# A change to a kernel

A Trainium2 kernel in raw Bass. Each change is traced through the code before it is run; then its result is given, and at the end why.

## The inputs

From the reference program:

~~~python
D_MODEL = 1024
BATCH = 1
SEQ = 256
DEPTH = 4
N_MIXERS = 3
BLOCK = 128
N_BUCKETS = 32
MAX_DISTANCE = 128
N_BIAS_CH = 16
DA_HEADS = 8
DA_QK_DIM = 64
DA_V_DIM = 2 * DA_QK_DIM
SB_HEADS = 16
SB_DIM = D_MODEL // SB_HEADS
SW_Q_HEADS = 16
SW_KV_HEADS = 4
SW_DIM = 64
SW_WINDOW = 128
D_FF = 2752
CONV_W = 3
EPS = 1e-6
NEG = -1e30
N_A = (DEPTH + 2) // 3
N_B = (DEPTH + 1) // 3
N_C = DEPTH // 3
DEPTH_2 = 1
PLE_DIM = 256
D_POOL = 512
POOL_WINDOWS = (2, 4, 8, 16)
N_POOL_GROUPS = len(POOL_WINDOWS)
POOL_GROUP = D_POOL // N_POOL_GROUPS
D_ATTN = D_MODEL - D_POOL
N_HEADS = 8
HEAD_DIM = D_ATTN // N_HEADS
MOBA_BLOCK = 256
MOBA_TOPK = 3
Q_CHUNK = 32
NUM_BUCKETS = 32
D_FF_2 = 2816
CONV_WIDTH = 3
D_IN = D_POOL + 3 * D_ATTN
_drawn_inputs = setup_inputs
def setup_inputs(seed=0):
    out = dict(first_inputs(seed))
    for name, value in second_inputs(seed + 1).items():
        if name != "x":
            out[name + "_2"] = value
    return out
def setup_inputs(seed=0):
    import zlib
    import numpy as np
    out = dict(_drawn_inputs(seed))
    spreads = {}
    factors = {'sw_sinks': 4.085, 'conv_b_2': 5.066}
    for name, (base, spread) in spreads.items():
        noise = np.random.default_rng([zlib.crc32(name.encode()), seed]).standard_normal(out[name].shape)
        drawn = base * np.exp(spread * noise) if base else spread * noise
        out[name] = __import__('jax').numpy.asarray(drawn.astype(out[name].dtype))
    for name, factor in factors.items():
        out[name] = (out[name] * factor).astype(out[name].dtype)
    return out
~~~

## The kernel

This version passes the check below. Parts that the changes do not touch are left out, as marked.

~~~python
from contextlib import ExitStack
import numpy as np
import concourse.bass as bass
import concourse.mybir as mybir
from concourse.alu_op_type import AluOpType as ALU
F32 = mybir.dt.float32
F32R = mybir.dt.float32r
ACT = mybir.ActivationFunctionType
P = 128
S = 256
QB = 128
D = 1024
DT = D // P
FT = 22
RING = 3
# ... lines 16 to 33 left out
        ("sb", 12), ("wo", 4), ("up", FT), ("down", DT),
        ("sw", 6), ("wo", 4), ("up", FT), ("down", DT),
        ("da", 12), ("wo", 4), ("up", FT), ("down", DT),
        ("mix", 9), ("wo", 4), ("up", FT), ("down", DT),
        ("gate", 4)):
    STAGES.append((_kind, _at, _count))
    _at += _count
SLOTS = 5
# ... lines 42 to 48 stand in the diff
FIRST_WEIGHTS = {}
for _kind, _first, _count in STAGES:
    FIRST_WEIGHTS[_first] = len(WEIGHTS)
    if _kind == "down":
        WEIGHTS += [_first + (UNITS * _j + UNITS - 1) // FT for _j in range(DOWN)]
    else:
        WEIGHTS += ([_first] if _kind == "gate" else []) + [_first + _j for _j in range(_count)]
CHUNKS = len(WEIGHTS)
EXP_AND_LN = 6
WINDOWS = (2, 4, 8, 16)
POOL_STEPS = sum(w.bit_length() - 1 + 4 for w in WINDOWS[:-1])
HALF = P // 2
def lambda_init(layer):
    return 0.8 - 0.6 * float(np.exp(-0.3 * layer))
def build(nc, xT, w_std, params, consts, lam, onehot, tables, pT, out):
    ctx = ExitStack()
    with ctx:
        def sb(name, shape, dt=F32):
            return ctx.enter_context(nc.sbuf_tensor(name, shape, dt))
        def sem(name):
            return ctx.enter_context(nc.semaphore(name))
# ... lines 70 to 76 left out
        act_hi, act_lo = act_both[:, :, 0, :], act_both[:, :, 1, :]
# ... lines 78 to 96 left out
        u_sb = sb("u_sb", [P, 4, S])
# ... lines 98 to 104 left out
        mixed_hi, mixed_lo = act_hi[:, FT - DT:FT, :], act_lo[:, FT - DT:FT, :]
        mix_rstd = acc[:, S:2 * S]
        cgate, cval = tmp[:, 0:3, :], tmp[:, 3:6, :]
        banks = [ctx.enter_context(nc.psum_tensor(f"bank{b}", [P, 2 * S], F32)) for b in range(8)]
        pj = banks[0:3]
        val_bank = banks[3:6]
# ... lines 111 to 118 left out
        bank_free = sem("bank_free")
# ... lines 120 to 148 left out
        xg_done = sem("xg_done")
        raw_used = sem("raw_used")
        first_scaled = sem("first_scaled")
        hf_done = sem("hf_done")
        h_hi_done = sem("h_hi_done")
        h_lo_even = sem("h_lo_even")
        h_lo_odd = sem("h_lo_odd")
# ... lines 156 to 165 stand in the diff
        bias_in = [sem(f"bias_in{b}") for b in range(2)]
        scores_done = sem("scores_done")
        scores_taken = sem("scores_taken")
        dve_step = sem("dve_step")
        nmax_ready = sem("nmax_ready")
        sink_shift = sem("sink_shift")
        exp_done = sem("exp_done")
# ... lines 173 to 211 left out
        def param(name, k=0, width=1):
            at = PARAM[name] + k
            return par[:, bass.ds(at, width)] if not isinstance(at, int) else par[:, at:at + width]
        def gain_of(app, k):
            if app == 8:
                return both_gains[:, k:k + 1]
            if app > 8:
                return param("ffn_pre", k)
            return param(("attn_norm", "ffn_norm")[app % 2], app // 2 * DT + k)
        def is_wide(ffn, j):
# ... lines 222 to 227 stand in the diff
        def raw_count(app, k):
            return app * DT + k + 1
        def raw_engine(app, k):
            if app > 8:
                return int(k not in (1, 3, 5))
            return int(app == 0 or k >= 6 or (app % 2 and k % 2))
        def raw_lo_count(app, k):
            e = raw_engine(app, k)
            return sum(raw_engine(a, t) == e for a in range(app + 1) for t in range(DT if a < app else k + 1))
# ... lines 237 to 242 left out
        def slot_of(c0, k):
            return (c0 + k) % RING
# ... lines 245 to 300 left out
        def _(act):
# ... lines 302 to 311 left out
            def squares(name, j, source=None):
                (a, b), (to, end), n = sum_part(name, j)
# ... lines 314 to 316 left out
                if source is None:
                    source = x[:, a:b, :].rearrange("p a b -> p (a b)")
                if name == "down3":
                    act.activation(sq[:, n, S:2 * S], source, ACT.Square, scale=root_gain[:, a:a + 1])
                act.activation(sq[:, n, to:end], source, ACT.Square).then_inc(sq_ready, 1)
# ... lines 322 to 326 left out
            def rms(norm, to=rstd[:, :]):
                act.wait_ge(stat_done, norm + 1)
                chain(act.activation(to, ov[:, 0:S], ACT.Ln, bias=odd[:, 7:8], scale=1.0 / D))
                act.activation(to, to, ACT.Exp, scale=-0.5).then_inc(rstd_done, 1)
# ... lines 331 to 366 left out
            def mix_high(half, tile):
                act.wait_ge(pv_done, half + 1)
                act.copy(act_hi[:, tile, :], ov[:, 0:S]).then_inc(mix_hi, 1)
            def head_squares(half, d_half, slot):
                act.wait_ge(pv_done, half + 1)
                act.copy(u_sb[:, slot, :], ov[:, 0:S]).then_inc(head_out, 1)
                act.wait_ge(head_out, d_half + 1)
                act.activation(u_sb[:, 2 + slot, :], u_sb[:, slot, :], ACT.Square).then_inc(head_sq, 1)
            def head_rms(d_half, slot):
                act.wait_ge(head_stat, d_half + 1)
                source = ov[:, S:2 * S] if slot else sc[1][:, 0:S]
                act.activation(u_sb[:, 2 + slot, :], source, ACT.Ln, bias=odd[:, 7:8],
                               scale=1.0 / P).then_inc(head_rstd, 1)
                act.wait_ge(head_rstd, d_half * 2 + 1)
                act.activation(u_sb[:, 2 + slot, :], u_sb[:, 2 + slot, :], ACT.Exp, scale=-0.5)\
                   .then_inc(head_rstd, 1)
            def head_high(d_half, slot, tile):
                act.wait_ge(head_norm, d_half + 1)
                act.copy(act_hi[:, tile, :], u_sb[:, slot, :]).then_inc(mix_hi, 1)
            def evac_qk(c, slot, to):
                act.wait_ge(used, c + 1)
                act.mul(proj[:, 2 * to, :], pj[slot][:, 0:S], 0.125)
                act.copy(proj[:, 2 * to + 1, :], pj[slot][:, S:2 * S]).then_inc(bank_free, 1)
# ... lines 390 to 437 left out
            for kind, c0, n in STAGES:
                if kind in ("da", "sb", "sw", "mix"):
# ... lines 440 to 460 left out
                    if kind in ("da", "mix"):
# ... lines 462 to 464 left out
                        def group(i, more):
                            q, s, d, t = (i * 2 + half, i * 2 + s_half, i * 2 + d_half, i * 2 + first_tile)
                            at = i * RING + (g0 + RING)
                            if not more and not da:
                                for g in range(4):
# ... lines 470 to 473 left out
                                    bank = pj[slot_of(g0, g // 2 * 2)]
# ... lines 475 to 481 left out
                            if more and not da:
                                act.wait_ge(widest_sum, WINDOWS[-1].bit_length() + 1)
                                act.copy(act_hi[:, 16 + len(WINDOWS) - 1, :], acc[:, S:2 * S]).then_inc(widest_hi, 1)
# ... lines 485 to 534 left out
                    elif kind == "sb":
# ... lines 536 to 552 left out
                        def a_exps(b, slot):
                            act.wait_ge(cum_done, b + slot + 1)
                            bank = (sc, tp)[slot]
                            for m in range(2):
                                act.activation(probT[:, slot, m, :], bank[m][:, 0:CAUSAL], ACT.Exp)\
# ... lines 558 to 590 left out
                    else:
# ... lines 592 to 598 left out
                        act.copy(u_sb[:, 0:2, :].rearrange("p a b -> p (a b)"), pj[slot_of(c0, 1)][:, :])\
# ... lines 600 to 627 left out
                elif kind == "wo":
# ... lines 629 to 631 left out
                    last_bank = val_bank[slot_of(c0, 3)]
                    def squared(k):
# ... lines 634 to 645 left out
                        source = (last_bank[:, 0:S] if k == 4 else
                                  pj[slot_of(c0, k)][:, 0:(b - a) * S])
                        squares(name, k, source)
                        for t in range(a, b):
                            act.mul(mixed_hi[:, t, :], source[:, (t - a) * S:(t - a + 1) * S],
                                    mixed_gains[:, t:t + 1]).then_inc(mixed_high, 1)
                        for t in range(a, b):
                            done = act.mul(tmp[:, t, :], source[:, (t - a) * S:(t - a + 1) * S], param("mix_post", t))
                        if k != 3:
                            done.then_inc(bank_free, 1)
                    def raw(*tiles):
# ... lines 657 to 660 left out
                    raw(0, 1)
                    squared(1)
                    raw(2, 3)
# ... lines 664 to 666 left out
                    raw(4, 5)
                    if layer == 4:
                        squared(3)
                        raw(6)
                        squared(4)
                        raw(7)
# ... lines 673 to 678 left out
                    else:
                        squared(3)
                        raw(6)
                        squared(4)
                        raw(7)
# ... lines 684 to 687 left out
                elif kind == "up":
                    convs = 2 if ffn < 4 else 1
                    def half_step(j, c, slot):
# ... lines 691 to 693 left out
                        act.activation(cgate[:, slot, :], pj[slot][:, 0:S], ACT.Identity, bias=par[:, at + 3:at + 4],
# ... lines 695 to 697 left out
                        act.copy(cval[0:HALF, slot, :], cgate[HALF:P, slot, :])
                        act.activation(cgate[0:HALF, slot, :], cgate[0:HALF, slot, :], ACT.Silu).then_inc(gated, 1)
                    def step(j, c, slot, split):
                        if ffn < 4 and isinstance(j, int) and j == FT - 1:
                            half_step(j, c, slot)
                            return
                        n_ = j + ffn * FT
                        act.wait_ge(used, c + 1)
                        act.wait_ge(act_free, n_ + 1)
                        wide = is_wide(ffn, j)
                        if wide:
                            for bank, to in ((pj, cgate), (val_bank, cval)):
                                act.copy(to[:, slot, :], bank[slot][:, S:2 * S]).then_inc(half_out, 1)
                        for v in range(convs):
                            bank, to = ((pj, cgate), (val_bank, cval))[v]
                            at = j * 8 + (4 * v + PARAM["conv"] + ffn * FT * 8) if ffn < 4 else j * 4 + PARAM["conv2"]
# ... lines 714 to 723 stand in the diff
                                act.wait_ge(first_scaled, first_scaled_count(ffn, 2 * j + v))
                            act.activation(to[:, slot, :], source, ACT.Identity,
                                           bias=col(3), scale=col(2)).then_inc(conv_init, 1)
                        split()
                        act.wait_ge(conv_part, (j * 3 + (ffn * FT * 3 + 3)) if ffn < 4 else (j * 2 + (4 * FT * 3 + 2)))
                        act.activation(cgate[:, slot, :], cgate[:, slot, :],
                                       ACT.Silu if ffn < 4 else ACT.Gelu_apprx_tanh).then_inc(gated, 1)
# ... lines 731 to 735 left out
                elif kind == "down":
                    load_tables(EXP_AND_LN)
                    name = f"down{layer}"
                    if layer < 4:
                        act.wait_ge(act_free, RING + ffn * FT)
                        act.copy(act_hi[HALF:P, FT - 1, :], act_lo[0:HALF, FT - 1, :].bitcast(F32))\
                           .then_inc(stacked, 1)
                    for k in range(DT):
# ... lines 744 to 747 left out
                        else:
# ... lines 749 to 753 left out
                            if k == 2:
                                act.wait_ge(p_in, 16)
                                act.copy(h_hi[:, DT - 2:DT, :], u_sb[:, 0:2, :]).then_inc(p_hi, 1)
# ... lines 757 to 776 left out
        def _(dve):
# ... lines 778 to 789 left out
            def add_squares(name, j):
# ... lines 791 to 808 left out
                for k, (a, b) in enumerate(terms):
# ... lines 810 to 813 left out
                    else:
                        dve.tensor_tensor(total, a, b, ALU.add).then_inc(acc_done, 1)
            def normalise(app, norm, behind=None, every=False):
# ... lines 817 to 821 left out
                for k in range(DT):
                    dve.scalar_tensor_tensor(hf[:, k, :], x[:, k, :], gain_of(app, k), rstd[:, :],
                                             ALU.mult, ALU.mult).then_inc(hf_done, 1)
# ... lines 825 to 837 left out
            def raw_low(app, k):
                dve.wait_ge(raw_hi, raw_count(app, k))
                dve.scalar_tensor_tensor(h_lo[:, k, :], x[:, k, :], gain_of(app, k), h_hi[:, k, :].bitcast(F32),
                                         ALU.mult, ALU.subtract).then_inc(raw_lo[1], 1)
            def scaled_first(c, to, factors):
                dve.wait_ge(used, c + 1)
                for t, factor in enumerate(factors):
                    last = dve.scalar_tensor_tensor(to[:, t, :], pj[c % RING][:, t * S:t * S + S], factor,
                                                    rstd[:, :], ALU.mult, ALU.mult)
                last.then_inc(bank_free, 1)
            def take_scores(half, s_half, turn, slot, sink, banks=sc):
# ... lines 849 to 851 left out
                for m in range(2):
                    table = (act_hi, act_lo)[m]
                    for qb, (a, b, keys) in enumerate(((0, QB, QB), (QB, CAUSAL, S))):
                        n = 2 * m + qb
                        bias = table[:, 8 + slot, keys - 1::-1].bitcast(F32)
                        last = dve.tensor_tensor_reduce(prob[:, slot, m, a:b], banks[m][:, a:b],
                                                        bias, 1.0, NEG * 10,
                                                        ALU.add, ALU.max, small[:, slot, 0, n:n + 1])
                last.then_inc(scores_taken, 1)
                dve.wait_ge(scores_taken, s_half + 1)
                if sink is None:
                    dve.tensor_scalar(small[:, slot, 1, :], small[:, slot, 0, :], -1.0, None, ALU.mult)\
                       .then_inc(nmax_ready, 1)
                else:
# ... lines 866 to 870 left out
                    dve.tensor_scalar(small[:, slot, 1, :], small[:, slot, 0, :], -1.0, None, ALU.mult)\
# ... lines 872 to 874 left out
            def divide(s_half, slot, sink, base, lam_col=None):
# ... lines 876 to 882 left out
                if sink:
                    step(dve.tensor_tensor(small[:, slot, 2, :], small[:, slot, 2, :], small[:, slot, 4, :], ALU.add))
                step(dve.reciprocal(small[:, slot, 3, :], small[:, slot, 2, :]))
                spans = ((0, QB), (QB, CAUSAL))
                if lam_col is None:
                    for m in range(2):
                        for qb, (a, b) in enumerate(spans):
                            n = 2 * m + qb
                            last = dve.tensor_scalar(prob[:, slot, m, a:b], prob[:, slot, m, a:b],
                                                     small[:, slot, 3, n:n + 1], None, ALU.mult)
                else:
                    step(dve.tensor_scalar(small[:, slot, 4, 0:2], small[:, slot, 3, 2:4], lam_col, None, ALU.mult))
                    for qb, (a, b) in enumerate(spans):
                        ins = dve.tensor_scalar(prob[:, slot, 1, a:b], prob[:, slot, 1, a:b],
                                                small[:, slot, 4, qb:qb + 1], None, ALU.mult)
                    step(ins)
                    for qb, (a, b) in enumerate(spans):
                        last = dve.scalar_tensor_tensor(prob[:, slot, 0, a:b], prob[:, slot, 0, a:b],
                                                        small[:, slot, 3, qb:qb + 1], prob[:, slot, 1, a:b],
                                                        ALU.mult, ALU.add)
                last.then_inc(probs_done, 1)
                return done
            def add_normed(factor, signal, after):
                def scaled(k):
                    dve.tensor_tensor(tmp[:, k, :], tmp[:, k, :], factor, ALU.mult).then_inc(dve_step, 1)
                    steps[0] += 1
                scaled(0)
                for k in range(DT):
# ... lines 911 to 913 left out
                    dve.tensor_tensor(x[:, k, :], x[:, k, :], tmp[:, k, :], ALU.add).then_inc(signal, 1)
                    after(k)
            def mix_low(half, tile):
                dve.wait_ge(mix_hi, half + 1)
                dve.tensor_tensor(act_lo[:, tile, :], ov[:, 0:S], act_hi[:, tile, :].bitcast(F32),
                                  ALU.subtract).then_inc(mix_lo, 1)
            def head_normed(d_half, slot, da_layer):
                dve.wait_ge(head_rstd, d_half * 2 + 2)
                dve.scalar_tensor_tensor(u_sb[:, slot, :], u_sb[:, slot, :], odd[:, 4 + da_layer:5 + da_layer],
                                         u_sb[:, 2 + slot, :], ALU.mult, ALU.mult).then_inc(head_norm, 1)
            def head_low(half, slot, tile):
                dve.wait_ge(mix_hi, half + 1)
                dve.tensor_tensor(act_lo[:, tile, :], u_sb[:, slot, :], act_hi[:, tile, :].bitcast(F32),
# ... lines 927 to 957 left out
            dve.tensor_tensor(lam_prod[:, :], lam_sb[:, 0:4], lam_sb[:, 4:8], ALU.mult).then_inc(lam_dots, 1)
# ... lines 959 to 962 left out
            def first_layer(half, s_half):
                def scaled(*tiles):
                    for k in tiles:
                        dve.scalar_tensor_tensor(hf[:, k, :], x[:, k, :], gain_of(0, k), rstd[:, :],
                                                 ALU.mult, ALU.mult).then_inc(hf_done, 1)
# ... lines 968 to 980 left out
                for l in range(2):
                    dve.tensor_tensor(odd[:, 2 * l:2 * l + 1], odd[:, 2 * l + 1:2 * l + 2], odd[:, 2 * l:2 * l + 1],
                                      ALU.subtract).then_inc(dve_step, 1)
                    dve.tensor_scalar(odd[:, 4 + l:5 + l], param("subln", l), 1.0 - lambda_init(3 * l), None,
                                      ALU.mult).then_inc(dve_step, 1)
                    steps[0] += 2
                wait_step()
                for l in range(2):
                    dve.tensor_scalar(odd[:, 2 * l:2 * l + 1], odd[:, 2 * l:2 * l + 1], -lambda_init(3 * l), None,
                                      ALU.add).then_inc(dve_step, 1)
# ... lines 991 to 1002 left out
                for b in range(2):
                    dve.tensor_tensor_reduce(sq[:, 0, b * P:b * P + P], rstd[:, b * P:b * P + P], ident, 1.0, 0.0,
                                             ALU.mult, ALU.add, row_rstd[:, b:b + 1]).then_inc(row_rstd_done, 1)
# ... lines 1006 to 1018 left out
            for kind, c0, n in STAGES:
                if kind in ("da", "sb", "sw", "mix"):
# ... lines 1021 to 1031 left out
                    if kind == "mix":
# ... lines 1033 to 1036 left out
                        for k in range(DT):
                            last = dve.scalar_tensor_tensor(x[:, k, :], x[:, k, :], param("final_norm", k),
# ... lines 1039 to 1041 left out
                    if kind in ("da", "mix"):
# ... lines 1043 to 1047 left out
                        def widest_window():
# ... lines 1049 to 1063 left out
                            dve.scalar_tensor_tensor(src[:, 16:S], src[:, 16:S], 1.0 / w, u_sb[:, g, 16:S],
                                                     ALU.mult, ALU.subtract).then_inc(widest_sum, 1)
# ... lines 1066 to 1070 left out
                        def group(i, more):
# ... lines 1072 to 1075 left out
                            if not more and not da:
                                dve.wait_ge(pool_hi, 4)
                                for g in range(4):
                                    bank = pj[slot_of(g0, g // 2 * 2)]
                                    last = dve.scalar_tensor_tensor(act_lo[:, g, :], bank[:, g % 2 * S:g % 2 * S + S],
                                                                    param("pool_scale", g),
                                                                    act_hi[:, g, :].bitcast(F32),
                                                                    ALU.mult, ALU.subtract)
# ... lines 1084 to 1135 left out
                    elif kind == "sb":
                        def softplus(b, slot):
                            for m in range(2):
                                bank = (sc, tp)[slot]
                                dve.wait_ge(log_done, (b + slot) * 6 + m + 5)
                                dve.scalar_tensor_tensor(prob[:, slot, m, :], bank[m][:, 0:CAUSAL], 0.0,
                                                         prob[:, slot, m, :], ALU.max, ALU.add)\
# ... lines 1143 to 1193 left out
                elif kind == "wo":
# ... lines 1195 to 1197 left out
                    def added_to_x(k):
# ... lines 1199 to 1206 left out
                        bank = val_bank[slot_of(c0, 3)] if k == 4 else pj[slot_of(c0, k)]
                        dve.tensor_tensor(xk, bank[:, 0:(b - a) * S], xk, ALU.add)\
# ... lines 1209 to 1246 left out
                elif kind == "up":
                    def half_step(j, c, slot):
                        at = j * 8 + PARAM["conv"] + ffn * FT * 8
                        dve.wait_ge(conv_init, (j + ffn * FT) * 2 + 2)
                        dve.scalar_tensor_tensor(cgate[:, slot, 1:S], pj[slot][:, 0:S - 1], par[:, at + 1:at + 2],
                                                 cgate[:, slot, 1:S], ALU.mult, ALU.add).then_inc(conv_part, 3)
                        dve.wait_ge(conv_part, (j + ffn * FT) * 3 + 3)
                        dve.scalar_tensor_tensor(cgate[:, slot, 2:S], pj[slot][:, 0:S - 2], par[:, at:at + 1],
                                                 cgate[:, slot, 2:S], ALU.mult, ALU.add).then_inc(bank_free, 1)
                        split_to(weights_of(layer, c) + low_up(j))
                        dve.wait_ge(gated, j + ffn * FT + 1)
                        dve.tensor_tensor(cval[0:HALF, slot, :], cgate[0:HALF, slot, :], cval[0:HALF, slot, :],
                                          ALU.mult).then_inc(prod_done, 1)
                    def step(j, c, slot, split):
                        if ffn < 4 and isinstance(j, int) and j == FT - 1:
                            half_step(j, c, slot)
                            return
                        n_ = j + ffn * FT
                        convs = 2 if ffn < 4 else 1
# ... lines 1266 to 1268 left out
                        first = j < (2 if ffn < 4 else 1)
                        if first:
                            dve.wait_ge(used, c + 1)
                            if layer == 4:
                                for v, bank in enumerate((pj, val_bank)):
                                    dve.tensor_tensor(u_sb[:, v, :], bank[slot][:, S:2 * S], mix_rstd,
                                                      ALU.mult).then_inc(dve_step, 1)
                                for v, bank in enumerate((pj, val_bank)):
                                    dve.wait_ge(dve_step, steps[0] + v + 1)
                                    dve.tensor_tensor(u_sb[:, v, :], bank[slot][:, 0:S], u_sb[:, v, :],
                                                      ALU.add).then_inc(bank_free if v else dve_step, 1)
                                for v in range(2):
# ... lines 1281 to 1284 left out
                                    dve.tensor_tensor(u_sb[:, v, :], u_sb[:, v, :], rstd[:, :],
                                                      ALU.mult).then_inc(first_scaled, 1)
                                steps[0] += 3
                                dve.wait_ge(first_scaled, first_scaled_count(ffn, 1))
                            else:
                                for v, bank in enumerate((pj, val_bank)):
                                    dve.tensor_tensor(u_sb[:, 2 * j + v, :], bank[slot][:, 0:S], rstd[:, :],
                                                      ALU.mult).then_inc(first_scaled, 1)
                                split_to(weights_of(layer, c) + RING)
                        wide = is_wide(ffn, j)
# ... lines 1295 to 1304 stand in the diff
                                to[:, slot, lag:S], source(v)[:, 0:S - lag],
                                par[:, bass.ds(at + (4 * v + 2 - lag), 1)], to[:, slot, lag:S],
                                ALU.mult, ALU.add)
                        for v in range(convs):
                            dve.wait_ge(conv_init, init + (v + 1))
                            tap(v, 1).then_inc(conv_part, 1)
                        dve.wait_ge(conv_part, part + 1)
# ... lines 1312 to 1325 stand in the diff
                            if wide:
                                dve.wait_ge(bank_free, c + (RING + 1))
                            product = dve.tensor_tensor(cval[:, slot, :], source(1), cgate[:, slot, :], ALU.mult)
                            if first or wide:
                                product.then_inc(prod_done, 1)
                            else:
                                product.then_inc(bank_free, 1)
                                dve.wait_ge(bank_free, c + (RING + 1))
                                dve.memset(wait_mark[:, 0:1], 0.0).then_inc(prod_done, 1)
# ... lines 1335 to 1337 left out
                elif kind == "down":
                    name = f"down{layer}"
                    split_to(FIRST_WEIGHTS[c0] + AHEAD - 1)
                    for k in range(DT):
                        if layer < 4:
                            dve.wait_ge(used, c0 + k + 1)
                            dve.tensor_tensor(x[:, k, :], pj[slot_of(c0, k)][:, 0:S], x[:, k, :], ALU.add)\
                               .then_inc(x_main, 1)
                            dve.wait_ge(x_main, layer * DT + k + 1)
                            dve.tensor_tensor(x[:, k, :], pj[slot_of(c0, k)][:, S:2 * S], x[:, k, :], ALU.add)\
                               .then_inc(bank_free, 1)
                        else:
                            dve.wait_ge(half_out, WIDE_HALVES + k + 1)
                            dve.tensor_tensor(tmp[:, k, :], pj[slot_of(c0, k)][:, 0:S], tmp[:, k, :], ALU.add)\
# ... lines 1352 to 1356 left out
                        if layer == 4 and k == 3:
                            dve.wait_ge(p_hi, 1)
                            dve.tensor_tensor(h_lo[:, DT - 2:DT, :], u_sb[:, 0:2, :],
# ... lines 1360 to 1377 left out
                else:
                    for m, (a, b) in enumerate(OUT_TILES):
# ... lines 1380 to 1383 left out
                        dve.tensor_tensor(both, embedded[k][:, t * S:(t + b - a) * S], both, ALU.mult)\
                           .then_inc(bank_free, 1)
                        dve.wait_ge(bank_free, RING + c0 + m + 1)
                        dve.tensor_tensor(xk, xk, both, ALU.add).then_inc(out_ready, 1)
        @block.gpsimd
        def _(pool):
            def bias_dma(table, s, slot, pair, free=True):
                if free:
                    pool.wait_ge(scores_taken, s - 1)
                for m, to in enumerate((act_hi, act_lo)):
                    src = bass.AP(tensor=vec_dram, offset=pair * (2 * NVEC) + (table * 16 + m) * NVEC,
                                  ap=[[1, P], [1, S]])
                    pool.dma_start(to[:, 8 + slot, :].bitcast(F32), src).then_inc(bias_in[slot], 16)
# ... lines 1397 to 1402 left out
            def raw_low(app):
                for k in range(DT):
# ... lines 1405 to 1408 left out
                    pool.tensor_scalar(proj[:, k % 4, :], x[:, k, :], gain_of(app, k), None, ALU.mult)\
# ... lines 1410 to 1418 left out
            for t in range(2):
                pool.dma_start(u_sb[0:33, 2 * t:2 * t + 2, :].rearrange("p a b -> p (a b)")[:, 0:NVEC], onehot[t])\
# ... lines 1421 to 1424 left out
            for kind, c0, n in STAGES:
                if kind in ("da", "sw", "mix"):
# ... lines 1427 to 1439 left out
                    if kind == "mix":
                        pool.wait_ge(bank_free, RING + c0 + 2)
                        for g, w in enumerate(WINDOWS[:-1]):
                            src, k, at = u_sb[:, g, :], 1, 0
                            while k < w:
                                dst = sq[:, 0, at * S:at * S + S]
                                pool.tensor_copy(dst[:, 0:k], src[:, 0:k])
                                step(pool.tensor_tensor(dst[:, k:S], src[:, k:S], src[:, 0:S - k], ALU.add))
                                src, k, at = dst, 2 * k, 1 - at
                            dst = sq[:, 1, 0:S]
                            pool.tensor_tensor(dst[:, 0:16], src[:, 0:16], param("inv_count", 16 * g, 16), ALU.mult)
                            step(pool.tensor_scalar(dst[:, 16:S], src[:, 16:S], 1.0 / w, None, ALU.mult))
                            mean = sq[:, 1, S:2 * S]
                            step(pool.tensor_tensor(mean, dst, u_sb[:, g, :], ALU.subtract))
                            step(pool.tensor_copy(act_hi[:, 16 + g, :], mean))
                            step(pool.tensor_tensor(act_lo[:, 16 + g, :], mean,
                                                    act_hi[:, 16 + g, :].bitcast(F32), ALU.subtract))
                            if g in (1, 2):
                                bias_dma(table, s_half + g + 1, (g + 1) % 2, g + 1)
                    if kind == "da":
                        with pool.Fori(1, halves // 2) as i:
# ... lines 1461 to 1480 left out
                                pool.wait_ge(a_exp, i * 4 + (2 * slot + m + 1))
                                mask(probT, slot, m).then_inc(a_masked, 1)
                elif kind == "wo":
                    raw_low(app)
                    if layer < 4:
                        low_odd(app)
                    app += 1
# ... lines 1488 to 1504 stand in the diff
                    if layer == 4:
                        pool.dma_start(u_sb[:, 0:2, :], pT).then_inc(p_in, 16)
                    else:
                        raw_low(app)
                    layer += 1
        @block.tensor
        def _(pe):
            def product(dst, weights, moving, start=True, stop=True, shared=False):
                for k, ((wh, wl), (xh, xl)) in enumerate(zip(weights, moving)):
                    first, last = start and k == 0, stop and k == len(weights) - 1
                    pe.matmul(dst, wh, xh, start=first, stop=False, skip_group_check=shared)
# ... lines 1516 to 1518 left out
            def wide_product(bank, weights, moving, start, stop):
                for a in range(0, len(weights), 2):
                    tiles = range(a, min(a + 2, len(weights)))
                    for k in tiles:
                        pe.matmul(bank[:, 0:S], weights[k][1], moving[k][0], start=start and k == 0, stop=False,
                                  skip_group_check=True)
                    for k in tiles:
                        done = pe.matmul(bank[:, :], weights[k][0], moving[k][1], start=False,
# ... lines 1527 to 1539 left out
            def wide_outputs(slot, tile, bank):
                done = wide_product(bank, [w_tile(slot, k, 2 * P, tile * P) for k in range(DT)],
# ... lines 1542 to 1544 left out
            def first_outputs(app, sums, shared=True, raw=None, release=True):
                for k in range(DT):
                    if raw == "x" and k == 2:
                        pe.wait_ge(first_lo, 2)
                    if raw == "x" and k == 4:
                        bias_vectors()
                        pe.wait_ge(lo_ready, 1)
                    if raw == "second" and k == 4:
                        pe.wait_ge(lo_ready, 2)
                    if raw is None:
# ... lines 1555 to 1563 left out
                    if raw is None:
# ... lines 1565 to 1571 left out
                    if raw not in (None, "x", "second") and release and k < DT - 1:
                        done.then_inc(raw_used, 1)
                    if raw == "second":
# ... lines 1575 to 1579 left out
                    elif raw not in (None, "x", "raw") and k == (5 if raw == "down3" else {"d": 2, "w": 4}.get(raw[0], 5)):
                        statistic(raw)
                return done
            def pair(c, dsts, app, shared=True, raw=None, release=True):
                if raw == "x":
                    pe.wait_ge(first_lo, 1)
                    pe.wait_ge(bank_free, 1)
                elif raw == "second":
# ... lines 1588 to 1592 left out
                first_outputs(app, [(dst, lambda k, t=t: (w_tile(slot, k, 2 * P, t * P), h_tile(k), False))
                                    for t, dst in enumerate(dsts)], shared, raw, release).then_inc(used, 1)
            def project(c, slot, app=None, raw=None, release=True):
                if app is not None:
                    pair(c, (pj[slot][:, 0:S], pj[slot][:, S:2 * S]), app, raw=raw, release=release)
# ... lines 1598 to 1602 left out
            def project_part(c, tile, a, b):
                slot, bank = weight_slot(layer, c), pj[c % RING]
                if tile == 0 and a == 0:
                    chunk_ready(c)
                done = product(bank[:, tile * S:tile * S + S],
# ... lines 1608 to 1623 left out
            def out_part(c, slot, tile, a, b, dst=None, start=None):
# ... lines 1625 to 1628 left out
                done = product(pj[slot][:, tile * S:tile * S + S] if dst is None else dst,
                               [w_tile(weight_slot(layer, c), f, 2 * P, tile * P) for f in range(a, b)],
                               [(act_hi[:, f, :], act_lo[:, f, :]) for f in range(a, b)],
# ... lines 1632 to 1635 left out
            def project_tokens(c, blocks=(0, 1)):
                slot, bank = weight_slot(layer, c), pj[c % RING]
                for b in blocks:
                    for k in range(DT):
                        done = product(bank[:, b * S:(b + 1) * S], [h_tile(k, b * P, b * P + P)],
# ... lines 1641 to 1664 left out
            def two_parts(c, app):
                chunk_ready(c)
                slot, weights = slot_of(c, 0), weight_slot(layer, c)
                dsts = (pj[slot], val_bank[slot])
# ... lines 1669 to 1697 left out
            def scores(s_half, q_tile, k_tile, banks=None):
# ... lines 1699 to 1701 left out
                for m in range(2):
                    q = proj[64 * m:64 * m + 64, q_tile, :]
                    k = (u_sb[64 * m:64 * m + 64, -1 - k_tile, :] if k_tile < 0 else
# ... lines 1705 to 1714 left out
            def heads(half, slot, columns):
# ... lines 1716 to 1718 left out
                for m, a in enumerate(columns):
                    to = ov[n * m:n * m + n, :]
# ... lines 1721 to 1743 left out
            for kind, c0, n in STAGES:
                if kind in ("da", "mix"):
# ... lines 1746 to 1768 left out
                    def beside(i, more, k, part):
# ... lines 1770 to 1781 left out
                        elif k == 0:
                            bank = pj[slot_of(g0, (0, 2)[part])]
# ... lines 1784 to 1863 left out
                elif kind == "sb":
                    def sb_scores(b, slot):
                        bank = (sc, tp)[slot]
# ... lines 1867 to 2000 left out
                elif kind == "up":
                    def up(c, k):
# ... lines 2003 to 2008 left out
                        if is_wide(ffn, k):
                            wide_outputs(weights, 0, pj[slot])
                            wide_outputs(weights, 1, val_bank[slot]).then_inc(used, 1)
                            return
                        outputs(weights, 0, pj[slot][:, 0:S])
                        outputs(weights, 1, val_bank[slot][:, 0:S]).then_inc(used, 1)
# ... lines 2015 to 2028 left out
                elif kind == "down":
                    first = FIRST_WEIGHTS[c0]
# ... lines 2031 to 2033 left out
                    def down(f, a=0, b=FT):
                        pe.wait_ge(lo_ready, first + (f * FT + b - 1) // UNITS + 1)
                        if a == 0:
                            pe.wait_ge(bank_free, c0 + f + 1)
                        bank = pj[slot_of(c0, f)]
# ... lines 2039 to 2103 left out
def kernel(**inputs):
# ... lines 2105 to 2165 left out
    for name, source in (("mix_pre", "g_mix_pre_2"), ("mix_post", "g_mix_post_2"),
                         ("ffn_pre", "g_ffn_pre_2"), ("ffn_post", "g_ffn_post_2")):
# ... lines 2168 to 2177 left out
    rows = np.arange(P)
# ... lines 2179 to 2203 left out
~~~

## The check

Each version is built for the chip and then run in the instruction-level simulator with its race detector on. The run must end, and the outputs must be finite and agree with the reference within bounds. A version can fail by a data race, a semaphore race, a deadlock, NaN or inf, wrong values, a read of memory that it has not written, or a refusal by the build. The simulator fills memory that was never written with NaN and refuses most reads of bytes that still belong to an earlier tile.

## Change 1, to the kernel above

~~~diff
--- before.py
+++ after.py
@@ -42,7 +42,7 @@
 AHEAD = 5
 HIGH = 4
 RAW = 3
-WIDE_UP = (range(10, 20),) * 4 + (range(2, FT),)
+WIDE_UP = (range(3, FT - 1),) * 4 + (range(2, FT),)
 UNITS = STD // P
 DOWN = FT * DT // UNITS
 WEIGHTS = []
@@ -156,10 +156,10 @@
         conv_init = sem("conv_init")
         half_out = sem("half_out")
         half_added = sem("half_added")
-        wide_taps = sem("wide_taps")
         conv_part = sem("conv_part")
         gated = sem("gated")
         prod_done = sem("prod_done")
+        wide_product_done = sem("wide_product_done")
         act_hi_done = sem("act_hi_done")
         act_free = sem("act_free")
         stacked = sem("stacked")
@@ -222,6 +222,16 @@
             return j in WIDE_UP[ffn]
         def wide_count(ffn, j):
             return sum(len(WIDE_UP[f]) for f in range(ffn)) + j - WIDE_UP[ffn][0] + 1
+        def added_count(ffn, j, v):
+            if ffn < 4:
+                return wide_count(ffn, j) * 2 - 1 + v
+            return sum(len(r) for r in WIDE_UP[:4]) + wide_count(ffn, j)
+        def product_count(ffn, j):
+            layers = min(ffn, 4)
+            wide_ones = sum(len(WIDE_UP[f]) for f in range(layers))
+            if ffn < 4:
+                wide_ones += sum(k < j for k in WIDE_UP[ffn])
+            return ffn * FT + j + 1 - wide_ones
         WIDE_HALVES = 2 * sum(len(r) for r in WIDE_UP)
         def first_scaled_count(ffn, v):
             return 4 * ffn + v + 1
@@ -714,10 +724,11 @@
                             def col(k_):
                                 return par[:, bass.ds(at + k_, 1)]
                             raw = j < (2 if ffn < 4 else 1)
-                            source = u_sb[:, 2 * (j % 2) + v, :] if raw or wide else bank[slot][:, 0:S]
+                            summed = raw or (wide and ffn == 4)
+                            source = u_sb[:, 2 * (j % 2) + v, :] if summed else bank[slot][:, 0:S]
                             if wide:
-                                if v == 0:
-                                    act.wait_ge(half_added, wide_count(ffn, j))
+                                if v == 0 or ffn < 4:
+                                    act.wait_ge(half_added, added_count(ffn, j, v))
                                 else:
                                     act.wait_ge(bank_free, c + (RING + 1))
                             if raw:
@@ -1295,10 +1306,16 @@
                         if wide:
                             for v, (bank, to) in enumerate(((pj, cgate), (val_bank, cval))):
                                 dve.wait_ge(half_out, wide_count(ffn, j) * 2 - 1 + v)
-                                dve.tensor_tensor(u_sb[:, 2 * (j % 2) + v, :], bank[slot][:, 0:S], to[:, slot, :],
-                                                  ALU.add).then_inc(bank_free if v else half_added, 1)
+                                if ffn < 4:
+                                    dve.tensor_tensor(bank[slot][:, 0:S], bank[slot][:, 0:S], to[:, slot, :],
+                                                      ALU.add).then_inc(half_added, 1)
+                                else:
+                                    dve.tensor_tensor(u_sb[:, 2 * (j % 2) + v, :], bank[slot][:, 0:S], to[:, slot, :],
+                                                      ALU.add).then_inc(bank_free if v else half_added, 1)
                         def source(v):
-                            return u_sb[:, 2 * (j % 2) + v, :] if first or wide else (pj, val_bank)[v][slot][:, 0:S]
+                            if first or (wide and ffn == 4):
+                                return u_sb[:, 2 * (j % 2) + v, :]
+                            return (pj, val_bank)[v][slot][:, 0:S]
                         def tap(v, lag):
                             to = (cgate, cval)[v]
                             return dve.scalar_tensor_tensor(
@@ -1312,14 +1329,13 @@
                         tap(0, 2).then_inc(conv_part, 1)
                         if convs == 2:
                             dve.wait_ge(conv_part, part + 2)
-                            tap(1, 2).then_inc(wide_taps if wide else bank_free, 1)
+                            tap(1, 2).then_inc(bank_free, 1)
                         split()
+                        if convs == 2 and wide:
+                            return
                         dve.wait_ge(gated, n_ + 1)
                         if convs == 2:
-                            if wide:
-                                dve.wait_ge(wide_taps, wide_count(ffn, j))
-                            else:
-                                dve.wait_ge(bank_free, c + (RING + 1))
+                            dve.wait_ge(bank_free, c + (RING + 1))
                             dve.tensor_tensor(cval[:, slot, :], cgate[:, slot, :], cval[:, slot, :],
                                               ALU.mult).then_inc(prod_done, 1)
                         else:
@@ -1488,17 +1504,20 @@
                 elif kind == "up":
                     def split_act(j, c, slot):
                         n_ = j + ffn * FT
-                        pool.wait_ge(prod_done, n_ + 1)
-                        rows = slice(0, HALF if ffn < 4 and isinstance(j, int) and j == FT - 1 else P)
-                        pool.tensor_copy(act_hi[:, bass.ds(j, 1), :].squeeze(1) if not isinstance(j, int) else
-                                         act_hi[rows, j, :], cval[rows, slot, :]).then_inc(act_hi_done, 1)
+                        if ffn < 4 and is_wide(ffn, j):
+                            pool.wait_ge(gated, n_ + 1)
+                            pool.wait_ge(bank_free, c + (RING + 1))
+                            pool.tensor_tensor(cval[:, slot, :], cgate[:, slot, :], cval[:, slot, :],
+                                               ALU.mult).then_inc(wide_product_done, 1)
+                            pool.wait_ge(wide_product_done, wide_count(ffn, j))
+                        else:
+                            pool.wait_ge(prod_done, product_count(ffn, j))
+                        rows = slice(0, HALF if ffn < 4 and j == FT - 1 else P)
+                        pool.tensor_copy(act_hi[rows, j, :], cval[rows, slot, :]).then_inc(act_hi_done, 1)
                         pool.wait_ge(act_hi_done, n_ + 1)
                         pool.tensor_tensor(act_lo[rows, j, :], cval[rows, slot, :], act_hi[rows, j, :].bitcast(F32),
                                            ALU.subtract).then_inc(act_free, 1)
-                    with pool.Fori(0, n // RING) as i:
-                        for k in range(RING):
-                            split_act(i * RING + k, i * RING + (c0 + k), slot_of(c0, k))
-                    for j in range(n // RING * RING, n):
+                    for j in range(n):
                         split_act(j, c0 + j, slot_of(c0, j))
                     ffn += 1
                 elif kind == "down":
~~~

### Trace

1. Hunks in order.
- `WIDE_UP` for ffn 0-3 goes from 10..19 to 3..20 (18 tiles). ffn 4 stays 2..21 (20 tiles).
- Semaphore `wide_taps` goes and `wide_product_done` comes.
- `added_count` and `product_count` are new.
- ACT: for wide tiles in ffn<4, the conv source becomes `bank[slot][:, 0:S]`, with a `half_added` wait for each v.
- DVE: for ffn<4, the half sum is written in place in PSUM (`pj`, `val_bank`), both with `half_added`. `source` reads the bank, `tap(1, 2)` increments `bank_free`, and wide two-conv tiles return before the product.
- Pool: it multiplies `cgate` by `cval` for wide tiles in ffn<4. Other tiles wait `prod_done` at `product_count`. The `Fori` is unrolled.

2. `half_added` counts. For ffn 0, j=3, `wide_count` is 1, so the waits are 1 (v=0) and 2 (v=1), and DVE increments once per v. At j=20, `wide_count` is 18 and the waits are 35 and 36. For ffn 1, j=3, the count is 19 and the waits are 37 and 38. For ffn 4, four layers left 144 increments and each tile adds one (v=0; v=1 goes to `bank_free`). At j=2 the wait is 72 + (72+1) = 145, and at j=21 it is 72+92 = 164 against 144+20. The counts agree.

3. `half_out` counts. ACT increments twice per wide tile in every layer, and DVE waits `wide_count*2 - 1 + v`. `WIDE_HALVES` is 2*92 = 184, and the last tile of ffn 4 gives 92*2 = 184. The down stage of layer 4 continues from 185. Consistent.

4. `prod_done` counts. DVE increments for ffn 0 at j=0, 1, 2 and 21 (`half_step`). `product_count` gives 1, 2, 3, and at j=21 gives 22-18 = 4. ffn 1, j=0: 22+1-18 = 5. ffn 4, j=0: 88+1-72 = 17, after 16 increments; j=21 asks 38 = 16+22. ffn 4 has convs=1, so it never takes the new `return`. No starvation on the printed waits.

5. `bank_free` counts. Before, a wide tile gave one increment at the second add; now both adds use `half_added` and `tap(1, 2)` gives the one. There is still one per chunk, after the last bank read. Is every ACT bank read finished by then? `tap(v, 1)` waits `conv_init` at init+v+1, which ACT posts with its read of that bank. The S:2S copies are covered by `half_out`. PE's reuse of both banks is therefore ordered.

6. In-place sum, j=3. ACT copies pj S:2S into `cgate` (half_out 1), then val S:2S into `cval` (2). DVE waits 1 and rewrites pj 0:S while ACT is on `val_bank`, a different bank. DVE waits 2 before touching `val_bank`. ACT reads pj only after `half_added` 1, while DVE adds in `val_bank`; it reads val only after 2. DVE `tap(0, 1)` on pj waits `conv_init`, and ACT is then on val. No two engines meet in one bank.

7. Could the DVE tap read its own PSUM write stale? The Trainium skill's VectorE page says a same-engine read after write needs a semaphore, not queue order. The chain is add, `half_added`, ACT activation, `conv_init`, DVE wait, tap. That covers v=0, and v=1 has the same chain through 2*wc. The lag-2 taps wait `conv_part` for the lag-1 writes. Closed.

8. Does ACT overwrite `to` while the add still reads it? ACT's write of `cval[:, slot, :]` now waits `half_added` for v=1 too, so the add has finished with both operands.

9. Legality. The add has one PSUM input, one SBUF input and a PSUM output in F32, a 4-byte write. The skill's PSUM page allows one PSUM tensor input for VectorE. The next matmul group there: the first `wide_product` matmul carries `start` and clears the bits of the whole bank, S:2S included; `product` also starts. VectorE writes do not alter the bits, and nothing accumulates onto the sum.

10. Pool product, j=3: waits `gated` n_+1 and `bank_free` c+4. Silu on `cgate` posts `gated`, and ACT waited all three `conv_part` increments first. `tap(1, 2)` on `cval` posts `bank_free`. Could some other increment reach c+4 early? For j>=3, chunks c-3 to c are all freed by DVE in order. Items before c-3 are needed because PE's waits covered them before it wrote chunk c. So c+4 requires chunk c's own tap. The same holds at j=20.

11. Pool operands are all SBUF (`cgate` and `cval` are slices of `tmp`), so the PSUM ban is not met. The in-place elementwise product uses one address pattern. `wide_product_done` is posted once per wide tile: waited at 1 for j=3, 18 for j=20, 19 for ffn 1 j=3. Then come `tensor_copy`, the `act_hi_done` wait and the subtract. `act_hi_done` and `act_free` still rise once per tile.

12. Slot reuse without DVE's `gated` wait. At j=6, ACT waits `act_free` n_+1. With the three-slot offset this is the completion of tile 3's split, which follows the Pool product. ACT's next write of `cgate` or `cval` in that slot is ordered after it. DVE taps for tile 6 wait ACT's `conv_init`, so DVE running ahead cannot touch the slot. For j=21, the `half_step` lines holding its entry waits are left out; Pool already read `cval` of tile 18 there, and nothing printed weakens that guard.

13. A cycle? Pool j waits ACT and DVE of j; ACT j waits Pool j-3; ACT and DVE of j also wait for each other, but in turn: `half_out`, `half_added`, `conv_init`, `conv_part`, each posted before the next is waited for; PE j waits DVE j-3. DVE no longer waits for anything before its next tile except `split`, which is unchanged. No cycle.

14. Unrolled Pool loop: c = c0+j, slot (c0+j)%3, as the loop form gave. `rows` is 0:64 only for j=21 with ffn<4. All j are ints, so `is_wide`, `product_count` and `act_hi[rows, j, :]` are well formed.

15. New wide tiles 3..9 and 20 on PE: `up` branches on `is_wide(ffn, k)` and takes the same weight tiles. Are h_hi and h_lo complete at j=3? j=2 is outside the raw group (`j < 2`) and its product already uses both parts of every tile. The dispatch at lines 2015-2028 is left out, so whether j=3 and j=20 pass through `up` is not shown. j=21, the half tile, stays outside the range.

16. Old readers of `u_sb`: wide tiles in ffn<4 no longer use it, while tiles 0 and 1 keep it by `first`. `source` in DVE and `summed` in ACT choose alike: j<2 gives `u_sb`; ffn<4 wide gives the bank; ffn 4 wide gives `u_sb`.

17. Weighing: no printed line yields a fault. The riskiest access is the in-place PSUM sum, closed by `act.wait_ge(half_added, added_count(ffn, j, v))` followed by the `conv_init` wait. Second is Pool's product, closed by the `gated` and `bank_free` waits. Remaining doubt lies in the unseen PE dispatch for tiles 3 and 20 and any unseen user of `prod_done` or `wide_taps`. The forecast is that the version passes.

Verdict before the run: it passes the check (chance of passing: 85 in 100).

### Result

The version passed the check. It also gave the right result on a Trainium2 chip.

## Why change 1 passed

A near version failed with a semaphore race:

~~~text
SemaphoreRace: DVE (I-4332) increments semaphore 151:prod_done from 21 to 22 and is not ordered after Pool (I-7216)'s wait for it >= 20, which can be met by Pool (I-7214) (incremented it to 20) and also by this update: on hardware the wait may pass after either.
~~~

From that version to this one:

~~~diff
--- before.py
+++ after.py
@@ -160,4 +160,5 @@
         gated = sem("gated")
         prod_done = sem("prod_done")
+        wide_product_done = sem("wide_product_done")
         act_hi_done = sem("act_hi_done")
         act_free = sem("act_free")
@@ -226,4 +227,10 @@
                 return wide_count(ffn, j) * 2 - 1 + v
             return sum(len(r) for r in WIDE_UP[:4]) + wide_count(ffn, j)
+        def product_count(ffn, j):
+            layers = min(ffn, 4)
+            wide_ones = sum(len(WIDE_UP[f]) for f in range(layers))
+            if ffn < 4:
+                wide_ones += sum(k < j for k in WIDE_UP[ffn])
+            return ffn * FT + j + 1 - wide_ones
         WIDE_HALVES = 2 * sum(len(r) for r in WIDE_UP)
         def first_scaled_count(ffn, v):
@@ -1502,6 +1509,8 @@
                             pool.wait_ge(bank_free, c + (RING + 1))
                             pool.tensor_tensor(cval[:, slot, :], cgate[:, slot, :], cval[:, slot, :],
-                                               ALU.mult).then_inc(prod_done, 1)
-                        pool.wait_ge(prod_done, n_ + 1)
+                                               ALU.mult).then_inc(wide_product_done, 1)
+                            pool.wait_ge(wide_product_done, wide_count(ffn, j))
+                        else:
+                            pool.wait_ge(prod_done, product_count(ffn, j))
                         rows = slice(0, HALF if ffn < 4 and j == FT - 1 else P)
                         pool.tensor_copy(act_hi[rows, j, :], cval[rows, slot, :]).then_inc(act_hi_done, 1)
~~~

The easiest place to break is the tile product, which now has two producers: Pool for tiles 3 to 20 of ffn 0-3, DVE for the rest. In the near version both incremented `prod_done`, and Pool waited `n_ + 1`.

The message's wait for 20 is ffn 0, tile 19. Pool's own product makes 20 and tile 20's makes 21. The DVE update from 21 to 22 is then the half tile 21. That update could come early, because DVE returns from wide tiles without waiting for Pool. The ACT entry lines of `half_step` are left out; an `act_free` wait like `step`'s would tie tile 21 only to tile 18's split, which fits the message (likely). An early DVE increment could stand in for Pool's unfinished tile 19, so the wait would no longer show that this product is complete before the copy reads `cval`.

Now Pool alone posts `wide_product_done` and waits `wide_count(ffn, j)`. DVE alone posts `prod_done`, which Pool waits at `product_count(ffn, j)`: 1, 2, 3 and 4 in ffn 0. An increment from one engine can no longer meet a wait meant for the other's. The deciding rule is the message's: an update that could also meet a wait must be ordered after it, or after the increments that the wait counts. The in-place PSUM sum holds through `half_added`, then `conv_init`.

The trace in hindsight. The forecast was right. Steps 4 and 11 decided it by recounting `prod_done` and `wide_product_done`, but only as counts. No step says that each semaphore has one incrementing engine, or what a shared one would break, though steps 12 and 13 note that DVE can run ahead.

Step 16 is false in "j<2 gives `u_sb`": for ffn 4 the test is `j < 1`, so tile 1, which is not wide, reads the bank. ACT and DVE still agree there.

Step 12 (the `half_step` entry) and step 15 (the PE dispatch) rested on left-out lines. The result settles both doubts, and the one about unseen users of `prod_done` or `wide_taps`, for this version.

To carry over. When some iterations of a product move to another engine, check for every semaphore which engines increment it, and whether the one no longer held back can post a later count before an earlier wait is met; matching totals do not show this.
